# A change to a kernel

A Trainium2 kernel in Tile for eight cores. Each change is traced through the code before it is run; then its result is given, and at the end why.

## The inputs

From the reference program:

~~~python
D_MODEL = 1024
BATCH = 1
SEQ = 1024
DEPTH = 1
CHUNK = 64
N_MEM = 256
EPS = 1e-6
ROPE_THETA = 10000.0
NEG = -1e30
A_HEADS = 4
A_DK = 64
A_DV = 2 * A_DK
A_QK_W = A_HEADS * 2 * A_DK
A_WIDTH = A_HEADS * A_DV
Q_BLOCK = 128
B_HEADS = 8
B_DH = 64
B_WIDTH = B_HEADS * B_DH
B_LEFT_CHUNKS = 8
B_MAX_REL = 256
X_HEADS = 4
X_DH = D_MODEL // X_HEADS
D_FF = -(-(8 * D_MODEL) // (3 * 256)) * 256
OFF_QA = 0
OFF_KA = OFF_QA + A_QK_W
OFF_VA = OFF_KA + A_QK_W
OFF_QB = OFF_VA + A_WIDTH
OFF_KB = OFF_QB + B_WIDTH
OFF_VB = OFF_KB + B_WIDTH
OFF_GA = OFF_VB + B_WIDTH
OFF_GB = OFF_GA + D_MODEL
IN_COLS = OFF_GB + D_MODEL
kernel_name = "hybrid_diffattn_chunkband_memxattn_swiglu"
_drawn_inputs = setup_float32
def setup_float32(seed: int = 0) -> dict:
    key = jax.random.key(0)
    ks = jax.random.split(key, 24)
    nrm = lambda k, shape, sc: jax.random.normal(k, shape, jnp.float32) * sc
    gain = lambda k, shape: 1.0 + 0.05 * jax.random.normal(k, shape, jnp.float32)
    L = DEPTH
    return {
        "x": nrm(ks[0], (BATCH, SEQ, D_MODEL), 1.0),
        "mem": nrm(ks[1], (BATCH, N_MEM, D_MODEL), 1.0),
        "norm_mix_g": gain(ks[2], (L, D_MODEL)),
        "w_in": nrm(ks[3], (L, D_MODEL, IN_COLS), D_MODEL ** -0.5),
        "lam_q1": nrm(ks[4], (L, A_DK), 0.1),
        "lam_k1": nrm(ks[5], (L, A_DK), 0.1),
        "lam_q2": nrm(ks[6], (L, A_DK), 0.1),
        "lam_k2": nrm(ks[7], (L, A_DK), 0.1),
        "subln_g": gain(ks[8], (L, A_DV)),
        "rel_bias": nrm(ks[9], (L, B_HEADS, 2 * B_MAX_REL + 1), 0.1),
        "w_up_a": nrm(ks[10], (L, A_WIDTH, D_MODEL), A_WIDTH ** -0.5),
        "w_up_b": nrm(ks[11], (L, B_WIDTH, D_MODEL), B_WIDTH ** -0.5),
        "w_out": nrm(ks[12], (L, D_MODEL, D_MODEL), D_MODEL ** -0.5),
        "norm_cross_g": gain(ks[13], (L, D_MODEL)),
        "norm_mem_g": gain(ks[14], (L, D_MODEL)),
        "w_cq": nrm(ks[15], (L, D_MODEL, D_MODEL), D_MODEL ** -0.5),
        "w_ckv": nrm(ks[16], (L, D_MODEL, 2 * D_MODEL), D_MODEL ** -0.5),
        "w_co": nrm(ks[17], (L, D_MODEL, D_MODEL), D_MODEL ** -0.5),
        "norm_ffn_g": gain(ks[18], (L, D_MODEL)),
        "w_gate_up": nrm(ks[19], (L, D_MODEL, 2 * D_FF), D_MODEL ** -0.5),
        "w_down": nrm(ks[20], (L, D_FF, D_MODEL), D_FF ** -0.5),
        "norm_final_g": gain(ks[21], (D_MODEL,)),
    }
def setup_float32(seed=0):
    import zlib
    import numpy as np
    out = dict(_drawn_inputs(seed))
    spreads = {}
    factors = {'lam_k1': 4.019,
     'lam_q2': 4.261,
     'rel_bias': 8.0,
     'norm_cross_g': 8.0,
     'norm_mem_g': 7.287,
     'norm_ffn_g': 8.0}
    for name, (base, spread) in spreads.items():
        noise = np.random.default_rng([zlib.crc32(name.encode()), seed]).standard_normal(out[name].shape)
        drawn = base * np.exp(spread * noise) if base else spread * noise
        out[name] = __import__('jax').numpy.asarray(drawn.astype(out[name].dtype))
    for name, factor in factors.items():
        out[name] = (out[name] * factor).astype(out[name].dtype)
    return out
def setup_inputs():
    return {k: jnp.asarray(v).astype(jnp.bfloat16) for k, v in setup_float32(0).items()}
~~~

## The kernel

This version passes the check below.

~~~python
import numpy as np
import ml_dtypes
from concourse import mybir, bass
from concourse.libnrt import PhysicalAddress, logical_to_physical_core_id, get_dma_mask_from_physical
I32 = mybir.dt.int32
BF = mybir.dt.bfloat16
H = mybir.dt.float16
FR = mybir.dt.float32r
F32 = mybir.dt.float32
ACTF = mybir.ActivationFunctionType
ALU = mybir.AluOpType
AX = mybir.AxisListType
EPS = 1e-6
LAM_INIT = 0.8 - 0.6
def input_shard_spec():
    rows = (None, ("core_a", "core_b", "hbm"), None)
    return {"rel_bias": rows, "x": rows, "w_down": (None, None, "hbm"), "norm_final_g": ("hbm",)}
def _route(arm, src, dst):
    base = arm.logical - arm.logical % 8
    ps, pd = (logical_to_physical_core_id(base + r, 0) for r in (src, dst))
    pa = PhysicalAddress.from_phys(pd, node_id=arm.pa.node_id)
    return pa.rid, pa.pnc, get_dma_mask_from_physical(ps, pd)
def _consts():
    eye = np.eye(128, dtype=np.float32)
    anti = eye[::-1].copy()
    cm = np.concatenate([eye, anti], axis=1).astype(ml_dtypes.bfloat16)
    big = 60000.0
    mk = np.zeros((2, 24, 1024), np.float32)
    lo = (np.arange(1024) % 128) < 64
    tile_no = np.arange(1024) // 128
    for t in range(8):
        mk[0, t], mk[1, t] = (tile_no == t) * lo * big, (tile_no == t) * ~lo * -big
    mk[:, 8:16] = mk[:, 0:8]
    for t in range(4, 8):
        mk[0, 12 + t], mk[1, 12 + t] = (tile_no == t) * ~lo * big, (tile_no == t - 4) * lo * -big
    inv = 1.0 / (10000.0 ** (np.arange(0, 64, 2, dtype=np.float32) / 64))
    ang = np.arange(1024, dtype=np.float32)[None, :] * inv[:, None]
    c, s = np.cos(ang), np.sin(ang)
    tab = np.stack([np.concatenate([c, c], 0), np.concatenate([s, -s], 0)], axis=1)
    return cm, mk.astype(np.float16), np.ascontiguousarray(tab).astype(np.float16)
def kernel(tc, ins, outs):
    nc = tc.nc
    G8 = [list(range(8))]
    out = outs[0]
    x, mem, w_in = ins["x"], ins["mem"], ins["w_in"]
    cm_np, mk_np, tab_np = _consts()
    mk_d = nc.inline_tensor(mk_np, name="mk_const")
    cm_d = nc.inline_tensor(cm_np, name="cm_const")
    tab_d = nc.inline_tensor(tab_np, name="tab_const")
    def kp(w, n0=None, n1=None):
        a = w[0].rearrange("(k p) n -> p k n", p=128)
        return a if n0 is None else a[:, :, n0:n1]
    P = tc.tile_pool(name="P", bufs=1)
    pp = P.__enter__()
    PS = tc.tile_pool(name="PS", bufs=1, space=bass.MemoryType.PSUM)
    ps = PS.__enter__()
    def big():
        return ps.tile([128, 1024], F32, tag="big", bufs=3, name="big")
    def sm():
        return ps.tile([128, 512], F32, tag="sm", bufs=2, name="sm")
    def pst(dt):
        return ps.tile([128, 1024], dt, tag="sm", bufs=2, name="pst")
    def wtile(name, dt=BF):
        return pp.tile([128, 8, 1024], dt, tag="W", bufs=8, name=name)
    hT = wtile("hT", H)
    hv = hT[:].rearrange("p r (k f) -> p r k f", k=8)
    xall = wtile("xall")
    Win = wtile("Win")
    W_qk, W_vv, W_g, W_kv = Win[:, :, 0:256], Win[:, :, 256:384], Win[:, :, 448:704], Win[:, :, 704:960]
    W_ups, W_out, W_cq, W_co = (wtile(n) for n in ("W_ups", "W_out", "W_cq", "W_co"))
    CH = [(i * 512, min(512, 2816 - i * 512)) for i in range(6)]
    W_gu = {}
    Gr = pp.tile([128, 8, 256], H, name="Gr")
    yAr = pp.tile([128, 8, 128], H, name="yAr")
    yBr = pp.tile([128, 8, 64], H, name="yBr")
    KVr = pp.tile([128, 8, 512], H, name="KVr")
    cm = pp.tile([128, 256], BF, name="cm")
    ident, anti = cm[:, 0:128], cm[:, 128:256]
    id16 = pp.tile([128, 128], H, name="id16")
    id2 = pp.tile([128, 128], BF, name="id2")
    wz = pp.tile([128, 512], BF, name="wz")
    id2h = pp.tile([128, 128], H, name="id2h")
    zero = pp.tile([128, 128], H, name="zero")
    ones = pp.tile([128, 128], H, name="ones")
    onec = pp.tile([128, 1], BF, name="onec")
    gmx = pp.tile([8, 128], BF, name="gmx")
    grow = pp.tile([24, 128], BF, name="grow")
    gf = pp.tile([128, 4, 8], F32, name="gf")
    gb = pp.tile([128, 2, 8], BF, name="gb")
    xoT = pp.tile([128, 8, 128], BF, name="xoT")
    x1T = pp.tile([128, 8, 128], H, name="x1T")
    subg = pp.tile([128, 1], BF, name="subg")
    subf = pp.tile([128, 1], F32, name="subf")
    gfin = pp.tile([128, 512], BF, name="gfin")
    lamt = pp.tile([128, 4, 64], BF, name="lamt")
    lam = pp.tile([128, 8], F32, name="lam")
    EN = mybir.EngineType
    MS = tc.manual_schedule(engines={EN.PE, EN.Activation, EN.DVE, EN.SP, EN.Pool})
    MS.__enter__()
    V_par = xall[:, 6, 512:1024].bitcast(H)
    col = tc.collective(replica_groups=G8, shared_outs=[hT[:], Gr[:], yAr[:], yBr[:], KVr[:], V_par], sems=8)
    cc = col.__enter__()
    EP = tc.tile_pool(name="E", bufs=1)
    ep = EP.__enter__()
    tab = ep.tile([64, 2, 1024], H, name="tab")
    dgx = ep.tile([128, 128], H, name="dgx")
    x_own = ep.tile([128, 1024], BF, tag="xo", name="x_own")
    rs_own = ep.tile([128, 1], F32, name="rs_own")
    e1 = ep.tile([1, 384], BF, name="e1")
    e1h = ep.tile([1, 768], H, name="e1h")
    e1c = ep.tile([1, 1], F32, name="e1c")
    TB = ep.tile([128, 384], H, name="TB")
    QA = ep.tile([128, 1024], H, name="QA")
    KA = ep.tile([128, 1024], H, name="KA")
    QB = ep.tile([128, 1024], H, name="QB")
    KB = ep.tile([128, 1024], H, name="KB")
    NMA = ep.tile([128, 8, 65], H, name="NMA")
    NMB = ep.tile([128, 8], H, name="NMB")
    VV = ep.tile([128, 8, 193], H, name="VV")
    V_own = xall[:, 7, 512:1024].bitcast(H)
    yB_s = ep.tile([128, 8, 64], H, name="yB_s")
    mraw = xall[:, 0:2, :]
    mT = xall[:, 2:4, :].bitcast(H).rearrange("p a (b f) -> p (a b) f", f=256)
    DR = tc.tile_pool(name="DR", bufs=1, space=bass.MemoryType.DRAM)
    dr = DR.__enter__()
    extd = dr.tile([1, 768], H, name="extd")
    gated = dr.tile([8, 16], H, name="gated")
    nc.sync.dma_start(out=x_own[:], in_=x[0])
    nc.scalar.dma_start(out=cm[:], in_=cm_d[:, :])
    nc.scalar.dma_start(out=gmx[:], in_=ins["norm_mix_g"][0].rearrange("(k p) -> k p", p=128))
    for i, n in enumerate(["norm_mem_g", "norm_cross_g", "norm_ffn_g"]):
        nc.gpsimd.dma_start(out=grow[i * 8:(i + 1) * 8, :], in_=ins[n][0].rearrange("(k p) -> k p", p=128))
    nc.gpsimd.dma_start(out=gfin[0:1, :], in_=ins["norm_final_g"].rearrange("(o d) -> o d", o=1))
    nc.gpsimd.dma_start(out=e1[:, 0:384], in_=ins["rel_bias"][0, :, 129:513])
    mask_rows = ((QA, 0, 0, 8, 65), (KA, 1, 0, 8, 65), (QB, 0, 8, 20, 1), (KB, 1, 8, 20, 1))
    pid = nc.sync.partition_id()
    wi = w_in[0].rearrange("(k p) n -> p k n", p=128)
    for i, off in enumerate([0, 1536, 512, 2048]):
        nc.sync.dma_start(out=Win[:, :, i * 64:(i + 1) * 64], in_=wi[:, :, bass.ds(pid * 64 + off, 64)])
    def load_w(W, n, ks=(0, 2, 4, 6)):
        for a in ks:
            b = a + (1 if len(ks) in (3, 5) else 2)
            nc.sync.dma_start(out=W[:, a:b, :], in_=kp(ins[n])[:, a:b, :])
    def load_gu(j, us=(0, 1), ks=(0, 4)):
        o, n = CH[j]
        if j not in W_gu:
            W_gu[j] = wtile(f"W_gu{j}").rearrange("p k (u n) -> p k u n", u=2)
        for u in us:
            for a in ks:
                b = a + (2 if ks == (0, 2) else 4)
                nc.sync.dma_start(out=W_gu[j][:, a:b, u, 0:n], in_=kp(ins["w_gate_up"], u * 2816 + o, u * 2816 + o + n)[:, a:b])
    gates = []
    def gate(ap):
        gates.append(1)
        nc.sync.dma_start(out=gated[len(gates):len(gates) + 1, :], in_=ap)
    epst = pp.tile([128, 2], F32, name="epst")
    ms0 = ep.tile([128, 8], F32, name="ms0")
    hs = ep.tile([128, 8, 128], H, tag="ys", name="hs")
    nc.vector.memset(wz[:], 0.0)
    nc.vector.memset(ones[:], 1.0)
    nc.vector.memset(onec[:], 0.25)
    nc.vector.memset(epst[:, 0:1], EPS)
    nc.vector.memset(epst[:, 1:2], 4 * EPS)
    pool = {"s": ep}
    def rsqrt_(y, m, eps, n=1):
        w = pool["s"].tile([128, 3, n], F32, tag="nw", bufs=3, name="nw")
        wi_ = w[:].bitcast(I32)
        nc.vector.tensor_scalar(w[:, 0], m, 256.0 * eps, None, ALU.add)
        nc.vector.tensor_scalar(wi_[:, 1], wi_[:, 0], 1, None, ALU.logical_shift_right)
        nc.vector.tensor_scalar(wi_[:, 1], wi_[:, 1], -1.0, float(0x5F3759DF), ALU.mult, ALU.add)
        for c in (3.0, 12.0):
            dst = w[:, 1] if c == 3.0 else y
            if n == 1:
                nc.vector.scalar_tensor_tensor(w[:, 2], w[:, 1], w[:, 0], w[:, 1], ALU.mult, ALU.mult)
            else:
                nc.vector.tensor_tensor(w[:, 2], w[:, 1], w[:, 1], ALU.mult)
                nc.vector.tensor_tensor(w[:, 2], w[:, 2], w[:, 0], ALU.mult)
            nc.vector.scalar_tensor_tensor(dst, w[:, 2], c, w[:, 1], ALU.subtract, ALU.mult)
    def transp(src, dst, ev):
        p = pst(BF)
        for k in range(8):
            nc.tensor.transpose(p[:, k * 128:(k + 1) * 128], src[:, k * 128:(k + 1) * 128], ident)
        pr = p[:].rearrange("p (k f) -> p k f", k=8)
        if ev == "dve":
            nc.vector.tensor_copy(dst[:, :, :], pr)
        else:
            nc.scalar.copy(dst[:, :, :], pr)
    nc.scalar.activation(ms0[:, 7:8], epst[:, 1:2], ACTF.Sqrt)
    def v3(ap, k=4):
        return ap.rearrange("p (k f) -> p k f", k=k)
    def warm(n):
        p = big()
        for _ in range(n):
            nc.tensor.matmul(p[:, 0:512], wz[:, 0:128], wz[:], start=True, stop=True)
    KS = ((0, 2), (2, 5), (5, 8))
    def norm_T(src, dg, dst, gain, a, b):
        p = sm()
        for k in range(a, b):
            nc.tensor.matmul(p[:, (k - a) * 128:(k - a + 1) * 128], src[:, k * 128:k * 128 + 128], dg, start=True, stop=True)
        nc.vector.tensor_tensor(dst[:, a:b, :], v3(p[:, 0:(b - a) * 128], b - a), gain[:, a:b].unsqueeze(2).to_broadcast([128, b - a, 128]), ALU.mult)
    warm(3)
    pgf = sm()
    nc.tensor.matmul(pgf[:, 0:8], gmx[:], ident[0:8, 0:8], start=True, stop=True)
    warm(3)
    nc.scalar.activation(big()[:, 0:512], x_own[:, 0:512], ACTF.Square, scale=1.0 / 32, accum_out=ms0[:, 0:1])
    nc.vector.scalar_tensor_tensor(hs[:, 0:4, :].rearrange("p k f -> p (k f)"), x_own[:, 512:1024], 1.0 / 1024, x_own[:, 512:1024], ALU.mult, ALU.mult, accum_out=ms0[:, 4:5])
    nc.vector.tensor_scalar(ms0[:, 5:6], ms0[:, 4:5], EPS, None, ALU.add)
    nc.vector.tensor_copy(id16[:], ident)
    nc.vector.tensor_copy(gf[:, 0, :], pgf[:, 0:8])
    nc.scalar.activation(ms0[:, 1:2], ms0[:, 0:1], ACTF.Sqrt, bias=ms0[:, 5:6])
    nc.vector.reciprocal(rs_own[:], ms0[:, 1:2])
    nc.vector.tensor_scalar(dgx[:], id16[:], rs_own[:], None, ALU.mult)
    nc.scalar.activation(ms0[:, 6:7], epst[:, 1:2], ACTF.Exp)
    for i, (a, b) in enumerate(KS):
        norm_T(x_own, dgx[:], hs, gf[:, 0], a, b)
        inc = cc.remote_dma_broadcast_einops(hT[:, :, a * 128:b * 128], hs[:, a:b, :].rearrange("p k f -> p (k f)"), remote_sem=cc.sems[4 + i], repeat="R p f -> S p R f")
        cc.wait_inc(cc.sems[4 + i], inc, acquire=[hT[:, :, a * 128:b * 128]])
    nc.vector.memset(QA[:], 0.0)
    nc.vector.memset(KA[:], 0.0)
    nc.vector.memset(QB[:], 0.0)
    nc.vector.memset(KB[:], 0.0)
    nc.gpsimd.dma_start(out=subg[:], in_=ins["subln_g"][0].rearrange("(p o) -> p o", o=1))
    for i, n in enumerate(["lam_q1", "lam_k1", "lam_q2", "lam_k2"]):
        nc.gpsimd.dma_start(out=lamt[:, i, :], in_=ins[n][0:1, :].to_broadcast([128, 64]))
    nc.gpsimd.memset(KA[64:65, :], 1.0)
    nc.gpsimd.memset(KB[0:1, :], 1.0)
    for tile_, side, a, b, row in mask_rows:
        nc.gpsimd.dma_start(out=tile_[row:row + b - a, :], in_=mk_d[side, a:b, :])
    nc.vector.memset(NMA[:], 0.0)
    nc.vector.memset(VV[:, :, 128:129], 1.0)
    transp(x_own, xoT, "act")
    gate(hs[0:1, 7, 0:16])
    nc.sync.dma_start(out=tab[:], in_=tab_d[:, :, :])
    nc.sync.dma_start(out=Win[:, :, 256:320], in_=wi[:, :, bass.ds(pid * 64 + 1024, 64)])
    nc.sync.dma_start(out=Win[:, :, 320:384], in_=wi[:, :, bass.ds(pid * 64 + 2560, 64)])
    nc.vector.memset(e1h[:, 384:768], 0.0)
    nc.vector.tensor_copy(e1c[:], e1[:, 383:384])
    nc.vector.tensor_scalar(e1h[:, 0:384], e1[:], e1c[:], 8.0, ALU.subtract, ALU.mult)
    nc.sync.dma_start(out=extd[:], in_=e1h[:])
    for t in range(2):
        nc.sync.dma_start(out=mraw[:, t, :], in_=mem[0, t * 128:(t + 1) * 128, :])
    nc.sync.dma_start(out=Win[:, :, 448:704], in_=wi[:, :, bass.ds(pid * 256 + 3072, 256)])
    ea = extd[:]
    nc.sync.dma_start(out=TB[:], in_=bass.AP(tensor=ea.tensor, offset=ea.offset, ap=[[1, 128], [1, 384]]))
    wk = ins["w_ckv"][0].rearrange("(k p) n -> p k n", p=128)
    nc.sync.dma_start(out=Win[:, :, 704:832], in_=wk[:, :, bass.ds(pid * 128, 128)])
    nc.sync.dma_start(out=Win[:, :, 832:960], in_=wk[:, :, bass.ds(pid * 128 + 1024, 128)])
    for i, n in enumerate(["w_up_a", "w_up_b"]):
        for a in (0, 2):
            nc.sync.dma_start(out=W_ups[:, i * 4 + a:i * 4 + a + 2, :], in_=kp(ins[n])[:, a:a + 2, :])
    load_w(W_out, "w_out")
    load_w(W_cq, "w_cq")
    cosT, sinT = tab[:, 0], tab[:, 1]
    raw, pqk = {}, {}
    def proj(half, blk, ks):
        for k in ks:
            nc.tensor.matmul(pqk[half, blk], W_qk[:, k, blk * 128:(blk + 1) * 128], hv[:, half * 4:half * 4 + 4, k, :], start=(k == 0), stop=(k == 7))
    def rcopy(half, blk):
        raw[half, blk] = ep.tile([128, 512], H, tag="raw", bufs=3, name="raw")
        nc.scalar.copy(raw[half, blk][:], pqk[half, blk])
    def rope(half, blk):
        hs_ = slice(half * 512, half * 512 + 512)
        A, B = ((QA, QB), (KA, KB))[blk]
        p = raw[half, blk]
        r1 = ep.tile([64, 512], H, tag="r1", name="r1")
        r2 = ep.tile([64, 512], H, tag="r2", name="r2")
        nc.vector.tensor_tensor(r1[:], p[0:64, :], cosT[:, hs_], ALU.mult)
        nc.vector.tensor_tensor(r2[0:32, :], p[32:64, :], sinT[32:64, hs_], ALU.mult)
        nc.vector.tensor_tensor(r2[32:64, :], p[0:32, :], sinT[0:32, hs_], ALU.mult)
        nc.vector.tensor_tensor(A[0:64, hs_], r1[:], r2[:], ALU.add)
        nc.gpsimd.tensor_copy(B[64:128, hs_], p[64:128, :])
    blocks = [(0, 0), (0, 1), (1, 0), (1, 1)]
    warm(1)
    pgf = sm()
    nc.tensor.matmul(pgf[:, 0:24], grow[:], ident[0:24, 0:24], start=True, stop=True)
    nc.vector.tensor_copy(gf[:, 1:4].rearrange("p a k -> p (a k)"), pgf[:, 0:24])
    warm(1)
    for hb in blocks[:3]:
        pqk[hb] = big()[:, 0:512]
    pqk[1, 1] = sm()[:]
    for a, b in KS[:2]:
        for hb in blocks:
            proj(*hb, range(a, b))
    for hb in blocks:
        proj(*hb, range(*KS[2]))
        rcopy(*hb)
        if hb != (1, 1):
            rope(*hb)
    yA_s = ep.tile([128, 8, 128], H, tag="ys", name="yA_s")
    rsm = ep.tile([128, 2], F32, name="rsm")
    rsl = ep.tile([128, 2], F32, name="rsl")
    rsh = ep.tile([128, 2], H, name="rsh")
    rbm = ep.tile([128, 256], F32, name="rbm")
    dgm = ep.tile([128, 2, 2, 128], H, name="dgm")
    def mem_stats(t):
        nc.scalar.activation(xall[:, 5, :], mraw[:, t, :], ACTF.Square, scale=0.5, accum_out=ms0[:, t + 2:t + 3])
    def mem_rstd():
        nc.scalar.activation(rsl[:], ms0[:, 2:4], ACTF.Sqrt, scale=1.0 / 256, bias=epst[:, 0:1])
        nc.scalar.activation(ms0[:, 6:7], epst[:, 1:2], ACTF.Exp)
        nc.vector.reciprocal(rsm[:], rsl[:])
        nc.gpsimd.tensor_copy(rsh[:], rsm[:])
        nc.gpsimd.tensor_tensor(rsl[:], rsm[:], rsh[:], ALU.subtract)
        for t in range(2):
            nc.gpsimd.tensor_scalar(dgm[:, 0, t], id16[:], rsm[:, t:t + 1], None, ALU.mult)
            nc.gpsimd.tensor_scalar(dgm[:, 1, t], id16[:], rsl[:, t:t + 1], None, ALU.mult)
    nc.gpsimd.memset(zero[:], 0.0)
    nc.gpsimd.tensor_scalar(id2h[:], ident, 2.0, None, ALU.mult)
    nc.gpsimd.tensor_scalar(id2[:], ident, 2.0, None, ALU.mult)
    nc.gpsimd.tensor_scalar(gb[:, 0], gf[:, 2, :], 0.5, None, ALU.mult)
    nc.gpsimd.tensor_copy(gb[:, 1], gf[:, 3, :])
    PTA = [ep.tile([128, 1024 - 128 * kt], H, name=f"PTA{kt}") for kt in range(8)]
    def pieces(lo, hi, step=512):
        c = lo
        while c < hi:
            n = min(hi, (c // step + 1) * step)
            yield c, n
            c = n
    def max_A(t):
        w = (t + 1) * 128
        p = big()
        for a, b in pieces(0, w):
            nc.tensor.matmul(p[:, a:b], QA[:, t * 128:(t + 1) * 128], KA[:, a:b], start=True, stop=True)
        nc.vector.tensor_reduce(NMA[:, t, 64:65], p[:, 0:w], AX.X, ALU.max, negate=True)
    def max_B(t):
        k0 = max(0, t - 4)
        w = (t + 1 - k0) * 128
        p = big()
        for a, b in pieces(0, w):
            nc.tensor.matmul(p[:, a:b], QB[:, t * 128:(t + 1) * 128], KB[:, k0 * 128 + a:k0 * 128 + b], start=True, stop=False)
        for kt in range(max(0, t - 2), t + 1):
            d = t - kt
            o = (kt - k0) * 128
            nc.tensor.matmul(p[:, o:o + 128], TB[:, d * 128:(d + 1) * 128], anti, start=False, stop=(o + 128 == w or (o + 128) % 512 == 0))
        nc.vector.tensor_reduce(NMB[:, t:t + 1], p[:, 0:w], AX.X, ALU.max, negate=True)
    def v_proj(t):
        p = sm()
        for i in range(2):
            for k in range(8):
                nc.tensor.matmul(p[:, i * 128:i * 128 + 128], hv[:, t + i, k, :], W_vv[:, k, :], start=(k == 0), stop=(k == 7))
        pv_ = p[:, 0:256].rearrange("p (t f) -> p t f", t=2)
        nc.scalar.copy(v3(V_own, 8)[:, t:t + 2, :], pv_[:, :, 0:64])
        nc.scalar.copy(VV[:, t:t + 2, 129:193], pv_[:, :, 64:128])
    def v_swap():
        for arm in tc.SwitchCoreId([EN.Pool], n=128):
            me = arm.logical % 8
            rid, pnc, mask = _route(arm, me, me ^ 1)
            cc.remote_dma_fused([bass.RemoteDMATransfer(srcs=[bass.Src(V_own)], dsts=[bass.Dst(V_par, rid=rid, pnc=pnc, write_sem=cc.sems[7].sem)], dma_engine_mask=mask)])
        nc.gpsimd.tensor_copy(VV[:, :, 64:128], v3(V_own, 8))
    def v_take():
        cc.wait_inc(cc.sems[7], 16, acquire=[V_par])
        nc.gpsimd.tensor_copy(VV[:, :, 0:64], v3(V_par, 8))
    def aug_A(hq):
        p = sm()
        for i in range(4):
            t = hq * 4 + i
            nc.tensor.matmul(p[0:65, i * 128:(i + 1) * 128], NMA[:, t, :], ident, start=True, stop=True)
        nc.scalar.copy(QA[64:65, hq * 512:(hq + 1) * 512], p[64:65, :])
    def aug_B(hq):
        p = big() if hq else sm()
        for i in range(4):
            t = hq * 4 + i
            nc.tensor.matmul(p[0:1, i * 128:(i + 1) * 128], NMB[:, t:t + 1], ident, start=True, stop=True)
        nc.scalar.copy(QB[0:1, hq * 512:(hq + 1) * 512], p[0:1, 0:512])
    def mem_T(t, a):
        p = pst(BF)
        for k in range(4):
            c = (a * 4 + k) * 128
            nc.tensor.transpose(p[:, k * 128:(k + 1) * 128], mraw[:, t, c:c + 128], ident)
        nc.vector.tensor_tensor(mT[:, a * 4:a * 4 + 4, t * 128:(t + 1) * 128], v3(p[:, 0:512]), gf[:, 1, a * 4:a * 4 + 4].unsqueeze(2).to_broadcast([128, 4, 128]), ALU.mult)
    def mem_rb():
        p = sm()
        for i in range(2):
            nc.tensor.matmul(p[:, 0:256], ones[:], dgm[:, i], start=(i == 0), stop=(i == 1))
        nc.scalar.copy(rbm[:], p[:, 0:256])
    def mem_k():
        p = big()
        for k in range(8):
            nc.tensor.matmul(p[:, 0:256], W_kv[:, k, 0:128], mT[:, k, :], start=(k == 0), stop=(k == 7))
        return p
    def mem_v():
        p2 = big()
        for t in range(2):
            for k in range(8):
                nc.tensor.matmul(p2[:, t * 128:(t + 1) * 128], mT[:, k, t * 128:(t + 1) * 128], W_kv[:, k, 128:256], start=(k == 0), stop=(k == 7))
        return p2
    def mem_kv_ev(p, p2):
        KV_s = ep.tile([128, 512], H, tag="xo", name="KV_s")
        for t in range(2):
            nc.scalar.activation(KV_s[:, 256 + t * 128:384 + t * 128], p2[:, t * 128:(t + 1) * 128], ACTF.Copy, scale=rsm[:, t:t + 1])
        nc.vector.tensor_tensor(KV_s[:, 0:256], p[:, 0:256], rbm[:], ALU.mult)
        inc = cc.remote_dma_broadcast_einops(KVr[:], KV_s[:], remote_sem=cc.sems[3], repeat="R p f -> S p R f")
        cc.wait_inc(cc.sems[3], inc, acquire=[KVr[:]])
    v_proj(0)
    v_proj(2)
    mem_stats(0)
    max_A(0)
    max_A(1)
    rope(1, 1)
    v_proj(4)
    mem_stats(1)
    max_A(2)
    max_A(3)
    v_proj(6)
    v_swap()
    PTB = []
    def PTB_tiles():
        lo = ep.tile([128, 3, 640], H, name="PTB_lo")
        PTB.extend(lo[:, kt, :] for kt in range(3))
        PTB.extend(ep.tile([128, 128 * (min(kt + 4, 7) - kt + 1)], H, name=f"PTB{kt}") for kt in range(3, 8))
        G.append(ep.tile([128, 8, 256], H, name="G_s"))
    G = []
    def st_A(kt):
        w = 1024 - kt * 128
        p = big()
        for a, b in pieces(0, w):
            nc.tensor.matmul(p[:, a:b], KA[:, kt * 128:(kt + 1) * 128], QA[:, kt * 128 + a:kt * 128 + b], start=True, stop=True)
        nc.scalar.activation(PTA[kt][:, :], p[:, 0:w], ACTF.Exp, scale=0.125)
    def st_B(kt):
        w = 128 * (min(kt + 4, 7) - kt + 1)
        p = big()
        for a, b in pieces(0, w):
            nc.tensor.matmul(p[:, a:b], KB[:, kt * 128:(kt + 1) * 128], QB[:, kt * 128 + a:kt * 128 + b], start=True, stop=(a != 0))
        m = min(w, 384)
        nc.tensor.matmul(p[:, 0:m], anti, TB[:, 0:m], start=False, stop=True)
        nc.scalar.activation(PTB[kt][:, :], p[:, 0:w], ACTF.Exp, scale=0.125)
    def g_mm(ab, hh, p=None, ks=range(8)):
        p = p or sm()
        for k in ks:
            nc.tensor.matmul(p[:, 0:512], W_g[:, k, ab * 128:ab * 128 + 128], hv[:, hh * 4:hh * 4 + 4, k, :], start=(k == 0), stop=(k == 7))
        return p, ab, hh
    def g_ev(p, ab, hh):
        nc.scalar.activation(G[0][:, hh * 4:hh * 4 + 4, ab * 128:(ab + 1) * 128], v3(p[:, 0:512]), ACTF.Tanh, scale=0.5)
    rs = ep.tile([128, 16], F32, name="rs")
    def pv(ts, PT, y, lag, w, vo, lo):
        p = sm()
        v = p[:, 0:len(ts) * w].rearrange("p (t f) -> p t f", f=w)
        for i, t in enumerate(ts):
            k0 = max(0, t - lag)
            for kt in range(k0, t + 1):
                o = (t - kt) * 128
                nc.tensor.matmul(v[:, i, :], PT[kt][:, o:o + 128], VV[:, kt, vo:vo + w], start=(kt == k0), stop=(kt == t))
            yield
        n = len(ts)
        r = rs[:, ts[0] + (8 if lo else 0):ts[0] + n + (8 if lo else 0)]
        nc.vector.reciprocal(r, v[:, :, lo:lo + 1].rearrange("p t o -> p (t o)"))
        d = w - 1
        src = v[:, :, 0:d] if lo else v[:, :, 1:w]
        nc.vector.tensor_tensor(y[:, ts[0]:ts[0] + n, :], src, r.unsqueeze(2).to_broadcast([128, n, d]), ALU.mult)
        yield
    def pv_A(ts):
        return pv(ts, PTA, yA_s, 8, 129, 0, 128)
    def pv_B(ts):
        return pv(ts, PTB, yB_s, 4, 65, 128, 0)
    def run(g):
        for _ in g:
            pass
    PTB_tiles()
    g0 = g_mm(0, 0, None, range(0, 4))
    max_A(4)
    max_A(5)
    mem_rstd()
    g_mm(*g0[1:], g0[0], range(4, 8))
    max_A(6)
    max_A(7)
    aug_A(0)
    g_ev(*g0)
    g0 = g_mm(1, 0, big(), range(0, 6))
    aug_A(1)
    g_mm(*g0[1:], g0[0], range(6, 8))
    mem_T(0, 0)
    g_ev(*g0)
    def lambda_(i):
        l2 = xall[:, 7, 0:256].bitcast(F32).rearrange("p (a f) -> p a f", a=2)
        if i == 0:
            nc.vector.tensor_tensor(l2[:, 0], lamt[:, 0], lamt[:, 1], ALU.mult)
            nc.vector.tensor_tensor(l2[:, 1], lamt[:, 2], lamt[:, 3], ALU.mult)
            nc.vector.tensor_reduce(lam[:, 0:2], l2, AX.X, ALU.add)
        elif i == 1:
            nc.scalar.activation(lam[:, 2:4], lam[:, 0:2], ACTF.Exp)
        else:
            nc.vector.tensor_tensor(lam[:, 4:5], lam[:, 3:4], lam[:, 2:3], ALU.subtract)
            nc.vector.tensor_scalar(lam[:, 5:6], lam[:, 4:5], -LAM_INIT, None, ALU.add)
            nc.vector.tensor_scalar(subf[:], subg[:], 1.0 - LAM_INIT, None, ALU.mult)
    for kt in range(8):
        st_A(kt)
        max_B(kt)
        if kt == 2:
            mem_T(0, 1)
        if kt == 0:
            mem_rb()
        if kt in (1, 2, 3):
            lambda_(kt - 1)
        if kt == 1:
            g0 = g_mm(0, 1)
        if kt == 2:
            g_ev(*g0)
        if kt == 3:
            g0 = g_mm(1, 1)
        if kt in (3, 4):
            mem_T(1, kt - 3)
        if kt == 5:
            g_ev(*g0)
            inc = cc.remote_dma_broadcast_einops(Gr[:], G[0][:], remote_sem=cc.sems[0], rearrange="R p S f -> S p R f")
            cc.wait_inc(cc.sems[0], inc, acquire=[Gr[:]])
            gate(G[0][0:1, 7, 240:256])
            load_w(W_co, "w_co", (0, 1, 2))
        if kt == 6:
            aug_B(0)
            v_take()
    run(pv_A([0, 1, 2]))
    run(pv_A([3, 4, 5]))
    aug_B(1)
    run(pv_A([6, 7]))
    inc = cc.remote_dma_broadcast_einops(yAr[:], yA_s[:], remote_sem=cc.sems[1], rearrange="R p S f -> S p R f")
    cc.wait_inc(cc.sems[1], inc, acquire=[yAr[:]])
    gate(yA_s[0:1, 7, 0:16])
    load_w(W_co, "w_co", (3, 4, 5, 6, 7))
    load_gu(0, (0,), (0, 2))
    st_B(0)
    st_B(1)
    st_B(2)
    st_B(3)
    pb0 = pv_B([0, 1, 2, 3])
    next(pb0)
    next(pb0)
    o32 = xall[:, 4, 0:512].bitcast(H).rearrange("p (h f) -> p h f", h=4)
    osq = xall[:, 5, 0:512].bitcast(H).rearrange("p (h f) -> p h f", h=4)
    dgo = xall[:, 6, 0:512].bitcast(H).rearrange("p (h f) -> p h f", h=4)
    wtmp = ep.tile([128, 12], F32, name="wtmp")
    yv = yAr[:].rearrange("p (h c) f -> p h c f", c=2)
    st_B(4)
    for a in (0, 64):
        nc.vector.scalar_tensor_tensor(o32[:, :, a:a + 64], yv[:, :, 1, a:a + 64], lam[:, 5:6], yv[:, :, 0, 64 - a:128 - a], ALU.mult, ALU.add)
    for h in range(4):
        nc.vector.scalar_tensor_tensor(osq[:, h], o32[:, h], 2.0, o32[:, h], ALU.mult, ALU.mult, accum_out=wtmp[:, 4 + h:5 + h])
    next(pb0)
    st_B(5)
    next(pb0)
    pb1 = pv_B([4, 5, 6, 7])
    next(pb1)
    st_B(6)
    st_B(7)
    next(pb1)
    pgn = big()
    nc.tensor.matmul(pgn[:, 0:512], ones[0:1, :], gfin[0:1, :], start=True, stop=True)
    next(pb1)
    rsqrt_(wtmp[:, 8:12], wtmp[:, 4:8], EPS, 4)
    for h in range(4):
        nc.vector.tensor_scalar(dgo[:, h], id16[:], wtmp[:, 8 + h:9 + h], None, ALU.mult)
    nc.scalar.copy(gfin[:], pgn[:, 0:512])
    run(pb0)
    run(pb1)
    inc = cc.remote_dma_broadcast_einops(yBr[:], yB_s[:], remote_sem=cc.sems[2], rearrange="R p S f -> S p R f")
    cc.wait_inc(cc.sems[2], inc, acquire=[yBr[:]])
    gate(yB_s[0:1, 7, 0:16])
    load_gu(0, (0,), (4,))
    load_gu(0, (1,))
    load_gu(1)
    def up_mm(s_, p, cs):
        for i, c in enumerate(cs):
            for k in range(4):
                nc.tensor.matmul(p[:, i * 128:(i + 1) * 128], W_ups[:, s_ * 4 + k, c * 128:(c + 1) * 128], yT[:, s_ * 4 + k, :], start=(k == 0), stop=(k == 3))
    kp1 = mem_k()
    pto = big()
    for h in range(4):
        nc.tensor.matmul(pto[:, h * 128:(h + 1) * 128], o32[:, h, :], dgo[:, h], start=True, stop=True)
    kp2 = mem_v()
    yT = pp.tile([128, 8, 128], H, name="yT")
    nc.scalar.activation(yT[:, 0:4, :], v3(pto[:, 0:512]), ACTF.Copy, scale=subf[:])
    pu0 = sm()
    up_mm(0, pu0, range(0, 4))
    mem_kv_ev(kp1, kp2)
    load_gu(2)
    load_gu(3)
    DR.__exit__(None, None, None)
    EP.__exit__(None, None, None)
    col.__exit__(None, None, None)
    PS.__exit__(None, None, None)
    PS = tc.tile_pool(name="PT", bufs=1, space=bass.MemoryType.PSUM, reuse_waits="tile")
    ps = PS.__enter__()
    def bank(dt=F32):
        return ps.tile([128, 512 if dt == F32 else 1024], dt, tag="bank", bufs=6, name="bank")
    def rbank():
        return ps.tile([128, 512], F32, tag="res", bufs=2, name="rbank")
    LP = tc.tile_pool(name="L", bufs=1, reuse_waits="tile")
    lp = LP.__enter__()
    pool["s"] = lp
    W_dn, dn_w = [], []
    wd = ins["w_down"][0].rearrange("(k p) n -> p k n", p=128)
    def load_dn():
        a = len(W_dn)
        b = min(a + 16, 22)
        w = wtile("W_dn")[:].rearrange("p k (t n) -> p (k t) n", t=2)
        dn_w.append(w)
        W_dn.extend(w[:, i, :] for i in range(b - a))
        for c in range(a, b, 4):
            d = min(c + 4, b)
            nc.sync.dma_start(out=w[:, c - a:d - a, :], in_=wd[:, c:d, :])
    mgT = lp.tile([128, 8, 128], H, tag="s4", name="mgT")
    m1 = lp.tile([128, 8, 128], H, tag="s5", name="m1")
    m2 = lp.tile([128, 8, 128], H, tag="s6", name="m2")
    Gc = Gr[:].rearrange("p r (a f) -> p (r a) f", a=2)
    def up_ev(s_, p, cs):
        n = len(cs)
        sl = slice(cs[0], cs[0] + n)
        mo = (m1, m2)[s_]
        nc.vector.scalar_tensor_tensor(mo[:, sl], Gc[:, s_ * 8 + cs[0]:s_ * 8 + cs[0] + n], 1.0, v3(p[:, 0:n * 128], n), ALU.add, ALU.mult)
        if s_ == 1:
            nc.vector.tensor_tensor(mgT[:, sl], m1[:, sl], m2[:, sl], ALU.add)
    def up(s_, p, cs):
        up_mm(s_, p, cs)
        up_ev(s_, p, cs)
    up_ev(0, pu0, range(0, 4))
    up(0, bank(), range(4, 6))
    ybf = yBr[:].rearrange("p r f -> p (r f)")
    for a in (0, 2):
        pt = bank(H)
        for h in range(2):
            nc.tensor.transpose(pt[:, h * 128:(h + 1) * 128], ybf[:, (a + h) * 128:(a + h + 1) * 128], id16[:])
        (nc.vector.tensor_copy if a else nc.scalar.copy)(yT[:, 4 + a:6 + a, :], v3(pt[:, 0:256], 2))
    up(0, bank(), range(6, 8))
    up(1, bank(), range(0, 4))
    up(1, bank(), range(4, 6))
    up(1, bank(), range(6, 8))
    load_gu(4)
    st = lp.tile([128, 16], F32, name="st")
    def resid0(idm, baseT, hh):
        p = rbank()[:]
        nc.tensor.matmul(p, idm, baseT[:, hh * 4:hh * 4 + 4, :], start=True, stop=False)
        return p
    def resid1(p, W, actT, hh, ks):
        for c in range(4):
            for k in ks:
                cb = hh * 4 + c
                nc.tensor.matmul(p[:, c * 128:(c + 1) * 128], W[:, k, cb * 128:(cb + 1) * 128], actT[:, k, :], start=False, stop=(k == 7 and c == 3))
    def after(ps_, gain, cps, xg, sq, xT):
        lo, hi = slice(0, 4), slice(4, 8)
        for p, sl in zip(ps_, (lo, hi)):
            nc.vector.tensor_tensor(xg[:, sl], v3(p), gain[:, sl].unsqueeze(2).to_broadcast([128, 4, 128]), ALU.mult)
            if sl is lo:
                nc.scalar.activation(xT[:, lo], v3(p), ACTF.Copy, scale=cps)
        nc.scalar.activation(sq[:, hi], v3(ps_[1]), ACTF.Square, scale=cps)
        nc.vector.tensor_tensor(sq[:, lo], xT[:, lo], xT[:, lo], ALU.mult)
        return lambda: nc.scalar.activation(xT[:, hi], v3(ps_[1]), ACTF.Copy, scale=cps)
    def stats(sq, y, p=None):
        p = p or bank()
        for k in range(8):
            nc.tensor.matmul(p[:, 0:1], sq[:, k, :], onec[:], start=(k == 0), stop=(k == 7))
        rsqrt_(y, p[:, 0:1], EPS)
    xg = lp.tile([128, 8, 128], H, tag="s7", name="xg")
    sq = lp.tile([128, 8, 128], BF, tag="s8", name="sq")
    pr = [resid0(id2[:], xoT, hh) for hh in range(2)]
    for hh, ks in ((0, range(0, 4)), (1, range(0, 4)), (0, range(4, 8)), (1, range(4, 8))):
        resid1(pr[hh], W_out, mgT, hh, ks)
    late = after(pr, gb[:, 0], 0.5, xg, sq, x1T)
    load_gu(5)
    qT = lp.tile([128, 8, 128], H, tag="s3", name="qT")
    pc = lp.tile([128, 4, 256], H, tag="s0", name="pc")
    pT = lp.tile([128, 8, 128], H, tag="s1", name="pT")
    oT = lp.tile([128, 8, 128], H, tag="s5", name="oT")
    cmx = lp.tile([128, 4, 4], F32, name="cmx")
    dgh = lp.tile([128, 8, 128], H, tag="s6", name="dgh")
    rc = st[:, 0:1]
    def cq(ps_, h, ks):
        for c in range(2):
            for k in ks:
                nc.tensor.matmul(ps_[c], W_cq[:, k, (h * 2 + c) * 128:(h * 2 + c + 1) * 128], xg[:, k, :], start=(k == 0), stop=(k == 7))
    def qcopy(p, h, c=0, n=2):
        nc.scalar.activation(qT[:, h * 2 + c:h * 2 + c + n, :], v3(p, n), ACTF.Copy, scale=1.0 / 16)
    def halves():
        p = bank()
        return p[:, 0:256], (p[:, 0:128], p[:, 128:256])
    def score(h):
        s = bank()
        for c2 in range(2):
            nc.tensor.matmul(s[:, 0:256], qT[:, h * 2 + c2, :], KVr[:, h * 2 + c2, 0:256], start=(c2 == 0), stop=(c2 == 1))
        return s
    def smax(h, s):
        mx, mb, ls, rl = (cmx[:, h, i:i + 1] for i in range(4))
        nc.vector.tensor_reduce(mx, s[:, 0:256], AX.X, ALU.max, negate=True)
        nc.vector.tensor_scalar(mb, mx, rc, None, ALU.mult)
        nc.scalar.activation(pc[:, h, :], s[:, 0:256], ACTF.Exp, bias=mb, scale=rc, accum_out=ls)
    def sdiag(h):
        nc.vector.reciprocal(cmx[:, h, 3:4], cmx[:, h, 2:3])
        nc.vector.tensor_scalar(dgh[:, h, :], id16[:], cmx[:, h, 3:4], None, ALU.mult)
    def att_T(h):
        pt = bank()
        for m in range(2):
            nc.tensor.matmul(pt[:, m * 128:m * 128 + 128], pc[:, h, m * 128:(m + 1) * 128], dgh[:, h, :], start=True, stop=True)
        nc.scalar.copy(pT[:, h * 2:h * 2 + 2, :], v3(pt[:, 0:256], 2))
    def att_V(h):
        po = bank()
        for c2 in range(2):
            o = c2 * 128
            for m in range(2):
                nc.tensor.matmul(po[:, o:o + 128], KVr[:, h * 2 + c2, 256 + m * 128:384 + m * 128], pT[:, h * 2 + m, :], start=(m == 0), stop=(m == 1))
        nc.vector.tensor_copy(oT[:, h * 2:h * 2 + 2, :], v3(po[:, 0:256], 2))
    qp = [[bank()[:, 0:128] for _ in range(2)] for _ in range(2)]
    for ks in (range(0, 4), range(4, 8)):
        for h in range(2):
            cq(qp[h], h, ks)
            if ks[0]:
                for c in range(2):
                    qcopy(qp[h][c], h, c, 1)
                if h == 0:
                    stats(sq, rc)
    late()
    s0 = score(0)
    q2, q2h = halves()
    cq(q2h, 2, range(8))
    qcopy(q2, 2)
    s1 = score(1)
    smax(0, s0)
    smax(1, s1)
    q3, q3h = halves()
    cq(q3h, 3, range(8))
    sdiag(0)
    s2 = score(2)
    qcopy(q3, 3)
    att_T(0)
    sdiag(1)
    pr = [resid0(id16[:], x1T, 0)]
    att_T(1)
    smax(2, s2)
    s3 = score(3)
    att_V(0)
    smax(3, s3)
    pr.append(resid0(id16[:], x1T, 1))
    att_V(1)
    sdiag(2)
    resid1(pr[0], W_co, oT, 0, [0, 1])
    resid1(pr[1], W_co, oT, 1, [0, 1])
    att_T(2)
    sdiag(3)
    resid1(pr[0], W_co, oT, 0, [2, 3])
    att_V(2)
    att_T(3)
    resid1(pr[1], W_co, oT, 1, [2, 3])
    att_V(3)
    load_dn()
    x2T = lp.tile([128, 8, 128], H, name="x2T")
    xf = lp.tile([128, 8, 128], H, tag="s4", name="xf")
    sq2 = lp.tile([128, 8, 128], BF, tag="s8", name="sq2")
    resid1(pr[0], W_co, oT, 0, [4, 5])
    resid1(pr[0], W_co, oT, 0, [6, 7])
    resid1(pr[1], W_co, oT, 1, range(4, 8))
    after(pr, gb[:, 1], 1.0, xf, sq2, x2T)()
    load_dn()
    aT = lp.tile([128, 22, 128], BF, name="aT")
    rbf = lp.tile([128, 128], F32, name="rbf")
    dgf = lp.tile([128, 128], H, name="dgf")
    every = lp.tile([128, 2, 4, 2, 257], F32, name="every")
    x2P = dn_w[1][:, 6:8, :].bitcast(H).rearrange("p t (c f) -> p t c f", c=4)
    KB_ = ((0, 8), (8, 16), (16, 20), (20, 22))
    aP = [dn_w[1][:, 8 + i * 4:12 + i * 4, :].rearrange("p (t k) (c f) -> p t (k c) f", t=2, c=4) for i in range(2)]
    aP += [lp.tile([128, 2, b - a, 128], BF, name=f"aP{a}")[:] for a, b in KB_[2:]]
    C2 = tc.collective(replica_groups=G8, shared_outs=[every[:], x2P] + aP, sems=7)
    c2 = C2.__enter__()
    c2.wait_entry_barrier(synchronizes=[every[:], x2P] + aP)
    def pair_send(a, b):
        i = [n for n, (lo, hi) in enumerate(KB_) if lo <= a and b <= hi][0]
        for arm in tc.SwitchCoreId([EN.Pool], n=128):
            me = arm.logical % 8
            q = me % 2
            rid, pnc, mask = _route(arm, me, me ^ 1)
            def send(src, dst):
                c2.remote_dma_fused([bass.RemoteDMATransfer(srcs=[bass.Src(src)], dsts=[bass.Dst(dst, rid=rid, pnc=pnc, write_sem=c2.sems[i].sem)], dma_engine_mask=mask)])
            dst = aP[i][:, q, a - KB_[i][0]:b - KB_[i][0], :]
            send(aT[:, a:b, :], dst)
            nc.gpsimd.tensor_copy(dst, aT[:, a:b, :])
            if a == 0:
                send(x2T[:, 4 - 4 * q:8 - 4 * q, :], x2P[:, q])
                nc.gpsimd.tensor_copy(x2P[:, q], x2T[:, 4 * q:4 * q + 4, :])
    for j in range(6):
        o, n = CH[j]
        nb = n // 128
        def gu_mm(p, u, cb, ks):
            for k in ks:
                nc.tensor.matmul(p, W_gu[j][:, k, u, cb * 128:(cb + 1) * 128], xf[:, k, :], start=(k == 0), stop=(k == 7))
        pg = [bank() for _ in range(4)] if j == 0 else [bank()]
        if j == 0:
            for ks in (range(0, 4), range(4, 8)):
                for cb in range(4):
                    gu_mm(pg[cb][:, 0:128], 0, cb, ks)
            stats(sq2, st[:, 2:3], rbank())
            nc.vector.tensor_scalar(dgf[:], id16[:], st[:, 2:3], None, ALU.mult)
        else:
            for cb in range(nb):
                gu_mm(pg[0][:, cb * 128:(cb + 1) * 128], 0, cb, range(8))
        pu = bank()
        for cb in range(nb):
            gu_mm(pu[:, cb * 128:(cb + 1) * 128], 1, cb, range(8))
        if j == 0:
            pb_ = rbank()
            nc.tensor.matmul(pb_[:, 0:128], ones[:], dgf[:], start=True, stop=True)
            nc.scalar.copy(rbf[:], pb_[:, 0:128])
        pu = v3(pu[:, 0:n], nb)
        rbb = rbf[:].unsqueeze(1).to_broadcast([128, nb, 128])
        gs = lp.tile([128, 4, 128], H, tag="gs", bufs=2, name="gs")
        ur = lp.tile([128, 4, 128], BF, tag="ur", bufs=2, name="ur")
        th = lp.tile([128, 4, 128], H, tag="th", bufs=2, name="th")
        sg = lp.tile([128, 4, 128], BF, tag="sg", bufs=2, name="sg")
        if j == 0:
            for cb in range(4):
                nc.vector.tensor_tensor(gs[:, cb], pg[cb][:, 0:128], rbf[:], ALU.mult)
        else:
            nc.vector.tensor_tensor(gs[:, 0:nb], v3(pg[0][:, 0:n], nb), rbb, ALU.mult)
        nc.scalar.activation(th[:, 0:nb], gs[:, 0:nb], ACTF.Tanh, scale=0.5)
        nc.vector.tensor_tensor(ur[:, 0:nb], pu, rbb, ALU.mult)
        nc.vector.scalar_tensor_tensor(sg[:, 0:nb], th[:, 0:nb], 1.0, gs[:, 0:nb], ALU.add, ALU.mult)
        nc.vector.tensor_tensor(aT[:, j * 4:j * 4 + nb], sg[:, 0:nb], ur[:, 0:nb], ALU.mult)
        if j != 0 and j != 2:
            pair_send(*KB_[j - 2 if j > 2 else j // 2])
    nc.scalar.activation(st[:, 8:9], epst[:, 1:2], ACTF.Sqrt)
    ms3 = lp.tile([128, 8], F32, name="ms3")
    jk = lp.tile([128, 512], BF, tag="s3", name="jk")
    sxv = lp.tile([128, 2, 257], F32, name="sx")
    sx = sxv[:, :, 0:256].bitcast(BF)
    vq = [sxv[:, t, 256:257] for t in range(2)]
    rq = lp.tile([128, 3, 2, 4, 1], F32, name="rq")
    orow = out[0].rearrange("(r t p) f -> p t r f", t=2, p=128)
    def down_mm(p, t, lo, hi, ks):
        n = hi - lo
        for k in ks:
            i = [a <= k < b for a, b in KB_].index(True)
            nc.tensor.matmul(p[:, 0:n], aP[i][:, t, k - KB_[i][0], :], W_dn[k][:, lo:hi], start=(k == 0), stop=(k == 21))
            if k == 7:
                for c in range(n // 128):
                    nc.tensor.matmul(p[:, c * 128:(c + 1) * 128], x2P[:, t, lo // 128 + c, :], id2h[:], start=False, stop=False)
    def down_ev(p, t, lo, hi):
        n = hi - lo
        m = ms3[:, t * 4 + lo // 256:t * 4 + lo // 256 + 1]
        nc.scalar.activation(jk[:, 0:n], p[:, 0:n], ACTF.Square, scale=1.0 / 64, accum_out=m)
        if lo == 0:
            nc.vector.tensor_scalar(vq[t], m, 4.0, 2 * EPS, ALU.mult, ALU.add)
        else:
            nc.vector.scalar_tensor_tensor(vq[t], m, 4.0, vq[t], ALU.mult, ALU.add)
        nc.vector.tensor_tensor(sx[:, t, lo:hi], p[:, 0:n], gfin[:, lo:hi], ALU.mult)
    def collect(t, cuts):
        for arm in tc.SwitchCoreId([EN.Pool, EN.SP, EN.DVE, EN.Activation], n=128):
            me = arm.logical % 8
            r, q = me // 2, me % 2
            if me:
                rid, pnc, mask = _route(arm, me, 0)
                sem = c2.sems[4 if t == 0 else 5 if r == 0 else 6]
                def to0(src, dst):
                    return bass.RemoteDMATransfer(srcs=[bass.Src(src)], dsts=[bass.Dst(dst, rid=rid, pnc=pnc, write_sem=sem.sem)], dma_engine_mask=mask)
                moves = [to0(sxv[:, t, a:b], every[:, t, r, q, a:b]) for a, b in zip(cuts, cuts[1:])]
                for m in moves:
                    c2.remote_dma_fused([m])
                continue
            eng = {k: bin(_route(arm, k, 0)[2]).count("1") for k in range(1, 8)}
            for sem, lo, hi in (((4, 0, 4),) if t == 0 else ((5, 0, 1), (6, 1, 4))):
                srcs = [k for k in eng if lo <= k // 2 < hi]
                c2.wait_inc(c2.sems[sem], (len(cuts) - 1) * sum(eng[k] for k in srcs), acquire=[every[:, t, lo:hi]])
                if lo == 0:
                    nc.vector.tensor_copy(every[:, t, 0, 0, 256:257], vq[t])
                u, v, w = (rq[:, i, t, lo:hi] for i in range(3))
                nc.vector.tensor_tensor(u, every[:, t, lo:hi, 0, 256:257], every[:, t, lo:hi, 1, 256:257], ALU.add)
                nc.scalar.activation(v, u, ACTF.Sqrt)
                nc.vector.reciprocal(w, v)
                for k in range(lo, hi):
                    row, rstd = every[:, t, k, :, 0:256].bitcast(BF), rq[:, 2, t, k, :]
                    if k == 0:
                        nc.vector.tensor_scalar(row[:, 0, :], sx[:, t, 0:512], rstd, None, ALU.mult)
                        nc.vector.tensor_scalar(row[:, 1, :], row[:, 1, :], rstd, None, ALU.mult)
                    else:
                        nc.vector.tensor_scalar(row, row, rstd, None, ALU.mult)
                    nc.sync.dma_start(out=orow[:, t, k, :].rearrange("p (q f) -> p q f", q=2), in_=row)
    for i in range(4):
        c2.wait_inc(c2.sems[i], (32, 16, 16, 16)[i], acquire=[aP[i]] + ([x2P] if i == 0 else []))
    for t in range(2):
        for lo, hi in ((0, 384), (384, 512)):
            p = bank()
            down_mm(p, t, lo, hi, range(22))
            down_ev(p, t, lo, hi)
        collect(t, (0, 192, 257))
    C2.__exit__(None, None, None)
    MS.__exit__(None, None, None)
    LP.__exit__(None, None, None)
    PS.__exit__(None, None, None)
    P.__exit__(None, None, None)
~~~

## The check

Each version is built for the chip and then run in the instruction-level simulator with its race detector on. The run must end, and the outputs must be finite and agree with the reference within bounds. A version can fail by a data race, a semaphore race, a deadlock, NaN or inf, wrong values, a read of memory that it has not written, or a refusal by the build. The simulator fills memory that was never written with NaN and refuses most reads of bytes that still belong to an earlier tile. Tile gives a tile its slot at its first write; tiles of one tag take their slots in the order in which the code first writes them, while other ready work may be reordered; a deadlock over slots is found when the kernel is built. The race detector takes semaphore waits and drains, with what follows from them, as order. Queue order serves between TensorE's matmuls and transposes, except in the row-tile case below; on another engine it does not order a compute instruction's write after an earlier compute instruction's read, whatever the distance. It also counts as data races, when nothing orders them, two engines on one PSUM bank and 32-partition quadrant, reads included; two matmuls from different row tiles of one tiling mode into one bank and quadrant; and two Pool instructions in which different Q7 cores both read or both write the same 16 partitions, the cores being counted from each operand's start partition. A wait on an engine's compute instruction covers its earlier compute instructions. Most reads of SBUF or PSUM bytes last written under another tensor's name are refused, padding included.

## Change 1, to the kernel above

~~~diff
--- before.py
+++ after.py
@@ -853,22 +853,20 @@
             for sem, lo, hi in (((4, 0, 4),) if t == 0 else ((5, 0, 1), (6, 1, 4))):
                 srcs = [k for k in eng if lo <= k // 2 < hi]
                 c2.wait_inc(c2.sems[sem], (len(cuts) - 1) * sum(eng[k] for k in srcs), acquire=[every[:, t, lo:hi]])
-                if lo == 0:
-                    nc.vector.tensor_copy(every[:, t, 0, 0, 256:257], vq[t])
-                u, v, w = (rq[:, i, t, lo:hi] for i in range(3))
-                nc.vector.tensor_tensor(u, every[:, t, lo:hi, 0, 256:257], every[:, t, lo:hi, 1, 256:257], ALU.add)
-                nc.scalar.activation(v, u, ACTF.Sqrt)
-                nc.vector.reciprocal(w, v)
                 for k in range(lo, hi):
-                    row, rstd = every[:, t, k, :, 0:256].bitcast(BF), rq[:, 2, t, k, :]
-                    if k == 0:
-                        nc.vector.tensor_scalar(row[:, 0, :], sx[:, t, 0:512], rstd, None, ALU.mult)
-                        nc.vector.tensor_scalar(row[:, 1, :], row[:, 1, :], rstd, None, ALU.mult)
+                    own = vq[t] if k == 0 else every[:, t, k, 0, 256:257]
+                    nc.scalar.activation(rq[:, 0, t, k, :], every[:, t, k, 1, 256:257], ACTF.Sqrt, bias=own)
+                    row, rstd = every[:, t, k, :, 0:256].bitcast(BF), rq[:, 1, t, k, :]
+                    dst = orow[:, t, k, :].rearrange("p (q f) -> p q f", q=2)
+                    nc.vector.reciprocal(rstd, rq[:, 0, t, k, :])
+                    if k == 0 or k == lo:
+                        for q in range(2):
+                            src = sx[:, t, :] if k == q == 0 else row[:, q, :]
+                            nc.vector.tensor_scalar(row[:, q, :], src, rstd, None, ALU.mult)
+                            nc.sync.dma_start(out=dst[:, q, :], in_=row[:, q, :])
                     else:
                         nc.vector.tensor_scalar(row, row, rstd, None, ALU.mult)
-                    nc.sync.dma_start(out=orow[:, t, k, :].rearrange("p (q f) -> p q f", q=2), in_=row)
-    for i in range(4):
-        c2.wait_inc(c2.sems[i], (32, 16, 16, 16)[i], acquire=[aP[i]] + ([x2P] if i == 0 else []))
+                        nc.sync.dma_start(out=dst, in_=row)
     for t in range(2):
         for lo, hi in ((0, 384), (384, 512)):
             p = bank()
~~~

### Trace

1. The diff has one hunk, at the end of the kernel.
 - In `collect`, the copy of `vq[t]` into `every[:, t, 0, 0, 256:257]` goes, and so do the batched add, `Sqrt` and `reciprocal` over `lo:hi`.
 - Per k, a `Sqrt` activation takes `every[:, t, k, 1, 256:257]` with `bias=own`, and the reciprocal writes `rq[:, 1, t, k, :]`.
 - Rows k == 0 and k == lo are scaled and stored in two halves; the other rows stay whole.
 - The loop `for i in range(4): c2.wait_inc(c2.sems[i], (32, 16, 16, 16)[i], acquire=[aP[i]] ...)` is removed. It concerns `c2.sems[0..3]`, `aP[0..3]` and `x2P`.

2. New Sqrt operands. The input is `every[:, t, k, 1, 256:257]`, shape [128, 1], fp32 in SBUF. The bias is `vq[t]` or `every[:, t, k, 0, 256:257]`, also [128, 1] fp32. The output `rq[:, 0, t, k, :]` is [128, 1]. The Trainium skill's ScalarE page gives `func(scale * in + bias)` with a per-partition pointer bias, so the result is sqrt(in + own), the old sum followed by the old root. For k = 0 the own half is `vq[t]` on core 0, holding 4·m0 + 2·EPS + 4·m1, the value that the removed copy placed in `every`. The arithmetic is unchanged.

3. Are those bytes written before the read? For t = 0 the tuple is (4, 0, 4). One wait on `c2.sems[4]`, for (3 − 1) times the engine counts of cores 1 to 7, acquires `every[:, 0, 0:4]` before the k loop. Cores 1 to 7 send columns 0:192 and 192:257, so column 256 of each (r, q) other than (0, 0) has landed. The slot (0, 0) is no longer read at column 256. For t = 1, sem 5 covers r = 0 (core 1 only) and sem 6 covers r = 1 to 3, as before. This closes on the kept wait.

4. Row halves. For t = 0, k = 0: `row` is [128, 2, 512] bf16. With q = 0, `k == q == 0` is true, the source is `sx[:, 0, :]` of 512 bf16 and the destination is `row[:, 0, :]`, so the half never received is written before its DMA. With q = 1 the source is `row[:, 1, :]` in place, received from core 1. For k = 1, 2, 3 with lo = 0 the whole row is scaled in place. For t = 1, second tuple, lo = 1: k = 1 goes in halves, and q = 0 reads `row[:, 0, :]`, received from core 2. `dst[:, q, :]` is [128, 512], matching `row[:, q, :]`. The two DMAs write disjoint columns of `out`. Nothing is left out or stored twice.

5. Is `rq` safe? It is [128, 3, 2, 4, 1]; index 0 holds the root and index 1 the reciprocal, each slot (t, k) used once. ScalarE writes index 0 and VectorE reads it, an ordinary tile dependency that Tile tracks. VectorE then reads index 1 as a pointer scalar, again a tracked read-after-write. This closes.

6. The removed waits. Who writes `aP`? In `pair_send`, each core sends `aT[:, a:b, :]` to the peer's `aP[i][:, q, ...]` with `write_sem=c2.sems[i].sem`, and copies its own share locally with `nc.gpsimd.tensor_copy(dst, aT[:, a:b, :])`. On core 0, q = 0: it fills its own `aP[i][:, 0]`, while `aP[i][:, 1]` is filled by core 1's DMA. `x2P` follows the same pattern at a == 0, where two sends on `sems[0]` account for 32; the other three semaphores get 16 each.

7. Which other line waits for `sems[0..3]`? `c2.wait_entry_barrier` stands before any send and only establishes that the peer may write. `collect` waits on `sems[4]`, `[5]` and `[6]`, and on core 0 alone. No printed line waits on sems 0 to 3 once the loop is gone. Could a later wait stand in for them? `collect(0, ...)` comes after `down_mm` for t = 0, so it is too late for the first reads.

8. Who reads? `down_mm(p, 0, 0, 384, range(22))` has as stationary operand `aP[i][:, 0, k - KB_[i][0], :]`, for k = 0 through 21, and `x2P[:, 0, ...]` at k == 7. On core 0 half t = 0 is its own copy, ordered by Tile. On core 1, with q = 1, half t = 0 is the remote half, written by core 0's DMA. Its first matmul therefore reads bytes that only a remote DMA writes. With t = 1 the roles swap: core 0 reads `aP[i][:, 1]`, which core 1 sent. So every core reads a remote half in one of its two passes.

9. Does local order cover the remote write? Tile sees the local Pool instructions and can make TensorE wait for them, including the send's issue on this core. That concerns outgoing data: the incoming write belongs to the peer's DMA, and its arrival is shown only by `c2.sems[i]`. The Trainium skill's DMA page says the ordering available is the completion semaphore at its full count; nothing here consumes it. The last block `aP[3]`, k = 20 and 21, is sent after j = 5, immediately before the down projection, so even timing gives a thin margin, and the peer can lag.

10. How does that show? The early blocks probably land in time, and a lucky schedule would give right values. A late peer would leave the remote half of `aP[2]` and `aP[3]`, tiles of pool `L`, without its data, giving a refused read; `aP[0]`, `aP[1]` and `x2P` are carved from `dn_w[1]`, a recycled `W` slot. Those need a late arrival. The detector needs none: remote DMA write against TensorE read, with no semaphore wait linking them, on every schedule.

11. Forecast. The `collect` rewrite holds up. The dropped waits leave the matmul reads of `aP` and `x2P` unordered with the peer's remote writes. That conflict is present on all cores and schedules, whereas the unwritten-byte read depends on timing. A data race is expected first.

Verdict before the run: it fails with a data race (chance of passing: 3 in 100).

### Result

The version read memory that it had not written, or went out of bounds.

~~~text
concourse.bass_interp.WorkerFailure: Worker process crashed during simulation: 6 (exit code 1), 7 (exit code 1), 8 (exit code 1)
Worker 6 raised RuntimeError: Attempt to read data for sbuf tensor W_dn_1460 (id: 116) accessed memory that's potentially conflicting with
- W_co_106 (line 64, id: 12)
(The other workers' errors are in this exception's `raised`, and on stderr.)
~~~

## Trying a fix

Steps 6 to 9 found it: no wait on `c2.sems[0..3]` remains. `W_dn_1460` is likely `dn_w[1]`, holding `aP[0]`, `aP[1]` and `x2P`; worker 6 read a half not yet received, still bytes of `W_co_106`. The four announcements must return before `down_mm`.

~~~diff
--- before.py
+++ after.py
@@ -868,4 +868,6 @@
                         nc.vector.tensor_scalar(row, row, rstd, None, ALU.mult)
                         nc.sync.dma_start(out=dst, in_=row)
+    for i in range(4):
+        c2.wait_inc(c2.sems[i], (32, 16, 16, 16)[i], acquire=[aP[i]] + ([x2P] if i == 0 else []))
     for t in range(2):
         for lo, hi in ((0, 384), (384, 512)):
~~~

Every matmul read of `aP` and `x2P` again waits for the peer's full count: 32 for the two sends on `sems[0]`, 16 on each other semaphore. The new risk is a fault of the rewritten `collect` that the crash hid, such as the Sqrt with `bias=own` or the half-row stores. Its operands are covered by the waits on `sems[4]` to `sems[6]` and by tracked writes, so a pass is likely. Chance of passing: 91 in 100.

The patched version passed the check.

The pass confirms that restoring the waits removes the refused read and that the rewritten `collect` runs correctly with them; the patched version was not run on a chip. It does not test the half-row stores or the biased `Sqrt` alone. The patch cures the fault and gives up the change's removal of the loop. Each wait again holds reads of the locally copied half too. The printed code shows no second place to mend.

## Why change 1 failed

The rule is that `wait_inc`, as this kernel calls it, executes nothing itself: it makes this core's later accesses to the buffers in `acquire=` wait for the count. Before the change, the loop over `c2.sems[0..3]` alone held the reads in `down_mm` for the peer's half.

The DMA page of the Trainium skill says only the full completion count shows that the data landed, so a chip's matmuls could take old bytes for the peer's activations.

The trace in hindsight. Steps 6 to 8 reached the removed waits, and the rewrite in steps 2 to 5 also stands in the patched version. The ranking in steps 10 and 11 failed. Step 10 said "The early blocks probably land in time" and put the refused read behind a race that "needs none". Nothing printed gave an arrival time. Of the receive buffers, `aP[3]`, whose margin step 9 called thin, and `aP[2]` are tiles outside the `W` slots, so the message cannot be about them.

The code showed the exposure. `x2P` is rows 6:8 of `dn_w[1]`, and `aP[0]` and `aP[1]` are rows 8:16, while the second `load_dn()` fills only rows 0:6. Fifteen `wtile` tiles share eight `W` slots; the fifteenth, `dn_w[1]`, follows the seventh, `W_co`, in one slot. With no wait, the simulator's refusal of another tile's bytes can stop the run at the read itself. The unordered pair of step 11 is also real, but no race report is shown.

To carry over. When a change drops a `wait_inc` with `acquire=`, find what the receive buffer's bytes held before; in a recycled slot whose half only the peer writes, weigh a refused read of the old tile's bytes ahead of a race report.
